# A change to a kernel

A Trainium2 kernel in Tile. Each change is traced through the code before it is run; then its result is given, and at the end why.

## The inputs

From the reference program:

~~~python
D_MODEL = 1024
BATCH = 1
SEQ = 256
DEPTH = 2
GRID_W = 64
CTX_LEN = 256
HEAD_DIM = 64
ROPE_BASE = 10000.0
RMS_EPS = 1e-6
GLA_HEADS = 4
GLA_DK = 32
GLA_DV = 64
GLA_LR = 16
GLA_NORMALIZER = 16.0
GLA_CHUNK = 64
DIFF_HEADS = 4
DIFF_HD = 64
DIFF_QB = 128
NA_HEADS = 4
NA_HD = 64
WIN_R = 8
WIN_C = 16
GLA_QK = GLA_HEADS * GLA_DK
GLA_V = GLA_HEADS * GLA_DV
DIFF_QK = DIFF_HEADS * 2 * DIFF_HD
DIFF_V = DIFF_HEADS * 2 * DIFF_HD
NA_W = NA_HEADS * NA_HD
MIX_WIDTH = GLA_V + DIFF_V + NA_W
IN_NAMES = ('gq', 'gk', 'gv', 'gg', 'gdf', 'gdb', 'dq', 'dk', 'dv', 'nq', 'nk', 'nv')
IN_SIZES = (GLA_QK, GLA_QK, GLA_V, GLA_V, GLA_LR, GLA_LR, DIFF_QK, DIFF_QK, DIFF_V, NA_W, NA_W, NA_W)
IN_COLS = sum(IN_SIZES)
FFN_DENSE = 2816
N_EXPERTS = 8
TOP_K = 2
FFN_EXPERT = 3584
N_DENSE = (DEPTH + 1) // 2
N_MOE = DEPTH // 2
kernel_name = 'hymba_gla_diff_natten_moe_prefix_dit'
_drawn_inputs = setup_inputs
def setup_inputs(seed: int = 0) -> dict:
    key = jax.random.key(seed)
    ks = jax.random.split(key, 24)
    f32 = jnp.float32
    nrm = lambda k, shape, s: jax.random.normal(k, shape, f32) * s
    D = D_MODEL
    return {
        'x': nrm(ks[0], (BATCH, SEQ, D), 1.0),
        'c': nrm(ks[1], (BATCH, D), 1.0),
        'ctx': nrm(ks[2], (BATCH, CTX_LEN, D), 1.0),
        'c_ctx': nrm(ks[3], (D,), 1.0),
        'w_mod': nrm(ks[4], (DEPTH, D, 6 * D), 0.5 * D ** -0.5),
        'b_mod': nrm(ks[5], (DEPTH, 6 * D), 0.01),
        'g_norm1': 1.0 + nrm(ks[6], (DEPTH, D), 0.1),
        'g_norm2': 1.0 + nrm(ks[7], (DEPTH, D), 0.1),
        'w_in': nrm(ks[8], (DEPTH, D, IN_COLS), D ** -0.5),
        'gla_w_dec_up': nrm(ks[9], (DEPTH, 2, GLA_LR, GLA_QK), GLA_LR ** -0.5),
        'gla_b_dec': nrm(ks[10], (DEPTH, 2, GLA_QK), 0.1),
        'gla_g_norm': 1.0 + nrm(ks[11], (DEPTH, GLA_DV), 0.1),
        'diff_lambda': nrm(ks[12], (DEPTH, 4, DIFF_HD), 0.1),
        'diff_g_norm': 1.0 + nrm(ks[13], (DEPTH, 2 * DIFF_HD), 0.1),
        'na_rpb': nrm(ks[14], (DEPTH, NA_HEADS, 2 * WIN_R - 1, 2 * WIN_C - 1), 0.1),
        'w_out': nrm(ks[15], (DEPTH, MIX_WIDTH, D), MIX_WIDTH ** -0.5),
        'w_ffn_gate': nrm(ks[16], (N_DENSE, D, FFN_DENSE), D ** -0.5),
        'w_ffn_up': nrm(ks[17], (N_DENSE, D, FFN_DENSE), D ** -0.5),
        'w_ffn_down': nrm(ks[18], (N_DENSE, FFN_DENSE, D), FFN_DENSE ** -0.5),
        'w_router': nrm(ks[19], (N_MOE, D, N_EXPERTS), D ** -0.5),
        'w_moe_gate': nrm(ks[20], (N_MOE, N_EXPERTS, D, FFN_EXPERT), D ** -0.5),
        'w_moe_up': nrm(ks[21], (N_MOE, N_EXPERTS, D, FFN_EXPERT), D ** -0.5),
        'w_moe_down': nrm(ks[22], (N_MOE, N_EXPERTS, FFN_EXPERT, D), FFN_EXPERT ** -0.5),
        'g_final': 1.0 + nrm(ks[23], (D,), 0.1),
    }
def setup_inputs(seed=0):
    import zlib
    import numpy as np
    out = dict(_drawn_inputs(seed))
    spreads = {}
    factors = {'b_mod': 3.014,
     'gla_b_dec': 6.884,
     'gla_g_norm': 3.104,
     'diff_lambda': 4.234,
     'na_rpb': 33.234}
    for name, (base, spread) in spreads.items():
        noise = np.random.default_rng([zlib.crc32(name.encode()), seed]).standard_normal(out[name].shape)
        drawn = base * np.exp(spread * noise) if base else spread * noise
        out[name] = __import__('jax').numpy.asarray(drawn.astype(out[name].dtype))
    for name, factor in factors.items():
        out[name] = (out[name] * factor).astype(out[name].dtype)
    return out
~~~

## The kernel

This version passes the check below. Parts that the changes do not touch are left out, as marked.

~~~python
import math
from contextlib import ExitStack
import numpy as np
import concourse.bass as bass
import concourse.tile as tile
from concourse import mybir
from concourse.bass import ds, ts
from concourse.masks import make_identity
from concourse._compat import with_exitstack
F32 = mybir.dt.float32
F32R = mybir.dt.float32r
U32 = mybir.dt.uint32
# ... lines 13 to 16 left out
PSUM = bass.MemoryType.PSUM
P = 128
D = 1024
KD = 8
NL = 256
NT = 512
FD = 2816
FE = 3584
NE = 8
# ... lines 26 to 29 left out
NBIG = 4
CAPS = [P] * NBIG + [P // 2] * (NE - NBIG)
LN_EXP = "natural_log_exp_and_others"
# ... lines 33 to 73 left out
    same = (p[:, None] // 64) == (p[None, :] // 64)
# ... lines 75 to 77 left out
def hybrid_backbone_kernel(
# ... lines 79 to 81 left out
    w_router, wm_g, wm_u, wm_d, g_final, k_tab, k_mask, out,
):
# ... lines 84 to 91 left out
    const = ctx.enter_context(tc.tile_pool(name="const", bufs=1))
# ... lines 93 to 98 left out
    res = ctx.enter_context(tc.tile_pool(name="res", bufs=1))
    xT = res.tile([P, KD, NT], F32, name="xT")
    vT = const.tile([P, 2, P], F32, name="vT")
    modT = [const.tile([P, 48, 2], F32, name=f"modT{l}") for l in range(2)]
    Sz = const.tile([P, KD, 32], F32, name="Sz")
    nc.gpsimd.memset(Sz, 0.0)
    big = ExitStack()
    wk = big.enter_context(tc.tile_pool(name="wk", bufs=2))
    hp = big.enter_context(tc.tile_pool(name="hp", bufs=1))
    wp = big.enter_context(tc.tile_pool(name="wp", bufs=2))
    pmm = big.enter_context(tc.tile_pool(name="pmm", bufs=2, space=PSUM))
    ptp = big.enter_context(tc.tile_pool(name="ptp", bufs=2, space=PSUM))
    psc = big.enter_context(tc.tile_pool(name="psc", bufs=4, space=PSUM))
    def tmp(name):
        return wk.tile([P, 512], F32, tag="t", name=name, bufs=8)
    def bank(pool, name):
        return pool.tile([P, 512], F32, tag="b", name=name)
    def load_w(dram, kk, n):
        w32 = wp.tile([P, 2048], F32, tag="w32", name="w32", bufs=3)
        wh = wp.tile([P, 2048], F32R, tag="wh", name="wh", bufs=2)
        wl = wp.tile([P, 2048], F32R, tag="wl", name="wl", bufs=2)
        m = kk * n
        with tc.high_priority(offset=PRI):
            nc.sync.dma_start(w32[:, :m].rearrange("p (k n) -> p k n", n=n), dram)
            act(wh[:, :m], w32[:, :m], AF.Copy)
            tt(wl[:, :m], w32[:, :m], f32(wh[:, :m]), ALU.subtract)
        return (wh[:, :m].rearrange("p (k n) -> p k n", n=n),
                wl[:, :m].rearrange("p (k n) -> p k n", n=n))
    def mm3(ps, stat, mov, first, last):
        (sh, sl), (mh, ml) = stat, mov
        mm(ps, lhsT=sh, rhs=mh, start=first, stop=False)
        mm(ps, lhsT=sh, rhs=ml, start=False, stop=False)
        mm(ps, lhsT=sl, rhs=mh, start=False, stop=last)
    nc.scalar.preload_act_table_set(LN_EXP)
# ... lines 133 to 147 left out
    sp = sps.enter_context(tc.tile_pool(name="sp", bufs=14))
    xld = []
    for t in range(4):
        xld.append(sp.tile([P, D], F32, tag="ld", name="xld"))
        nc.sync.dma_start(xld[t], (x if t < 2 else ctxt)[0, (t % 2) * P:(t % 2) * P + P, :])
    ssq0 = const.tile([P, 4], F32, name="ssq0")
    for t in range(4):
        jk = wp.tile([P, 1024], F32, tag="wmod", name="sqj", bufs=2)
# ... lines 156 to 161 left out
    act(ssq0, ssq0, AF.Ln, bias=eps_t, scale=1.0 / D)
# ... lines 163 to 172 left out
    gfT = vT[:, 0, 56:64]
# ... lines 174 to 180 left out
    def mod_finish(l, c0, ps, n):
        row = tmp("mrow")
        act(row[:, :n], ps[:, :n], AF.Copy)
        pt = bank(ptp, "ptmod")
# ... lines 185 to 187 left out
        mt = modT[l][:, c0 // P:c0 // P + nq, :]
        nc.vector.reduce_sum(mt, pt[:, :n].rearrange("p (q g s) -> p q s g", g=4, s=32)[:, :, 0:2, :], axis=AX.X)
        tt(mt, mt, bmT[l][:, c0 // P:c0 // P + nq].unsqueeze(2).to_broadcast([P, nq, 2]), ALU.add)
    def mod_cols(l, c0, n, pool=None):
        ps = bank(psc, "psmod")
        for k0 in (0, 4):
            if pool:
                w32 = pool.tile([P, D], F32, tag="ld", name="wmod0")
            else:
                w32 = wp.tile([P, 1024], F32, tag="wmod", name="wmod", bufs=2)
# ... lines 198 to 204 left out
    Amod = const.tile([P, 2, 2, KD, 2], F32, name="Amod")
    def make_A(l, n, ks=(0, 2, 4, 6)):
        g = (g1T if n == 0 else g2T)[l]
        o = 8 if n == 0 else 32
        for k in ks:
            a = Amod[:, l, n, k:k + 2]
            nc.vector.tensor_scalar_add(a, modT[l][:, o + k:o + k + 2, :], 1.0)
            tt(a, a, g[:, k:k + 2].unsqueeze(2).to_broadcast([P, 2, 2]), ALU.mult)
    def sumsq(acc, k, W):
# ... lines 214 to 216 left out
        if k == KD - 1:
# ... lines 218 to 220 left out
    def norm_rstd(acc, W):
        ps = bank(psc, "psn")
# ... lines 223 to 225 left out
        act(r[:, :W], ps[:, :W], AF.Ln, bias=eps_t, scale=1.0 / D)
        act(r[:, :W], r[:, :W], AF.Exp, scale=-0.5)
        return r
    def h_tiles():
        return (hp.tile([P, KD, NT], F32R, tag="hH", name="hH"),
                hp.tile([P, KD, NT], F32R, tag="hL", name="hL"))
    def norm_mod(l, n, r, W, h, ks=range(KD)):
        hH, hL = h
        o = 0 if n == 0 else 24
        for k in ks:
            t = tmp("nt")
            for s in range(W // NL):
                cs = slice(s * NL, s * NL + NL)
                sh = modT[l][:, o + k, s:s + 1]
# ... lines 240 to 256 left out
    class FirstProj:
        def __init__(self, l, W):
            self.l, self.W = l, W
        def load(self):
            g32 = tmp("g32")[:, :256]
            g = wk.tile([P, 512], F32R, tag="t", name="gdw", bufs=8)
# ... lines 263 to 266 left out
            self.ws = [(gv[:, 0], gv[:, 1]), load_w(win(self.l, C_GQ, 256), KD, 256)]
            self.ps = [bank(psc, "psp"), bank(pmm, "psp"), bank(pmm, "psp")]
        def load_v(self):
            self.wv = load_w(win(self.l, C_GV, 256), KD, 256)
        def run(self, h, ks):
            for k in ks:
                for i, (w, m0, mw, wc) in enumerate(((self.ws[0], 0, 32, NT), (self.ws[1], 0, P, self.W), (self.ws[1], P, P, NT))):
                    mm3(self.ps[i][:mw, :wc], (w[0][:, k, m0:m0 + mw], w[1][:, k, m0:m0 + mw]),
                        (h[0][:, k, :wc], h[1][:, k, :wc]), k == 0, k == KD - 1)
# ... lines 276 to 278 left out
    def proj_T(l, h, c0, ncols, W, dsts, rev=False, scale=None):
        hH, hL = h
        for b0 in range(0, ncols, 256):
            n = min(256, ncols - b0)
            w = load_w(win(l, c0 + b0, n), KD, n)
            for m0 in range(0, n, P):
# ... lines 285 to 287 left out
                for k in range(KD):
                    mm3(ps[:mw, :wcols], (w[0][:, k, m0:m0 + mw], w[1][:, k, m0:m0 + mw]),
                        (hH[:, k, :wcols], hL[:, k, :wcols]), k == 0, k == KD - 1)
# ... lines 291 to 297 left out
    def proj_tok(l, h, c0, ncols, tiles, dst, w0=None):
        hH, hL = h
        for b0 in range(0, ncols, 256):
            w = w0 or load_w(win(l, c0 + b0, 256), KD, 256)
            for t in tiles:
                ps = bank(pmm, "psq")
                for k in range(KD):
                    mm3(ps[:, :256], (hH[:, k, t * P:(t + 1) * P], hL[:, k, t * P:(t + 1) * P]),
                        (w[0][:, k, :], w[1][:, k, :]), k == 0, k == KD - 1)
                copy_bal(dst[:, t, b0:b0 + 256], ps[:, :256])
    def gla(l, h, fp, gqk, gv, gg, qdt, kit, stl, fill):
# ... lines 309 to 336 left out
        for d in range(2):
# ... lines 338 to 347 left out
            cum = tmp("gc")
# ... lines 349 to 377 left out
            S = None
            st = {}
            us = {}
            for tp in ((2, 0) if d == 0 else (2, 0)):
# ... lines 382 to 392 left out
                for n in order:
                    if n // 4 != tp // 2:
                        continue
                    st[n] = S
                    if n == order[-1]:
                        continue
                    pos = order.index(n)
                    Sn = stl[d][:, pos if full else (0, 1, 0, 2, 3, 4, 5)[pos], :]
                    if S is None:
                        nc.vector.tensor_copy(Sn, us[n])
                    else:
                        stt(Sn, S, dec[:, n:n + 1], us[n], op0=ALU.mult, op1=ALU.add)
                    S = Sn
# ... lines 406 to 409 left out
        for t in qt:
            parts = []
            for d in range(2):
# ... lines 413 to 417 left out
                am = (wk.tile([P, 512], F32, tag="att", name="gat", bufs=4) if d == 0 else tmp("gatb")).rearrange("p (h n) -> p h n", n=P)
# ... lines 419 to 425 left out
        for t in qt:
            po = bank(psc, "pso")
            first = [True, True]
            for d in range(2):
                for par in range(2):
                    n = 2 * t + par
                    if states[d][n] is None:
                        continue
                    mm(po[64 * par:64 * par + 64, :256], lhsT=qd[d][:, n * 64:n * 64 + 64], rhs=states[d][n],
                       start=first[par], stop=False, skip_group_check=True)
                    first[par] = False
# ... lines 437 to 460 left out
    def softmax_rows(ps, W, nsum, pe, col):
        mx = wk.tile([P, 1], F32, tag="mx", name="mx", bufs=6)
# ... lines 463 to 465 left out
        pt = bank(ptp, "ptp")
# ... lines 467 to 472 left out
        ps = [bank(psc, name) for _ in range(2)]
# ... lines 474 to 486 left out
    def diff(l, dq, dk, dv, heads, fill):
        for h in heads:
            for s in range(2 if l == 0 else 1):
# ... lines 490 to 492 left out
                aT = [wk.tile([P, 512], F32, tag="att", name="aT", bufs=4).rearrange("p (k n) -> p k n", n=NL)
                      for _ in range(nk // 2)]
                for qi in range(2):
                    pe = []
                    sm = wk.tile([P, 2], F32, tag="sm", name="sm", bufs=4)
# ... lines 498 to 540 left out
    def na(l, nq, nk_, nv, bias, fill):
        began = False
        for s in range(2 if l == 0 else 1):
# ... lines 544 to 546 left out
            for hp_ in range(2):
                aTs = [[wk.tile([P, 512], F32, tag="att", name="nT", bufs=4).rearrange("p (k n) -> p k n", n=NL)
                        for _ in range(nk // 2)] for _ in range(2)]
                for qi in range(2):
                    ps2 = scores("psn_", nq[:, hp_], nk_[:, hp_], W, s * NL + qi * P, k0)
                    for hh in range(2):
# ... lines 553 to 555 left out
                        sm = wk.tile([P, 2], F32, tag="sm", name="smn", bufs=4)
# ... lines 557 to 561 left out
                if not began:
                    began = True
                    yield
# ... lines 565 to 572 left out
    def residual(ps, l, g0, m, W):
        for s in range(W // NL):
            cs = slice(s * NL, s * NL + NL)
            stt(xT[:, m, cs], ps[:, cs], modT[l][:, g0 + m, s:s + 1], xT[:, m, cs], op0=ALU.mult, op1=ALU.add)
    def mixer(l, h, fp, fill):
# ... lines 578 to 581 left out
        zp = zs.enter_context(tc.tile_pool(name="zp", bufs=1, reuse_waits="tile"))
        zq = zr.enter_context(tc.tile_pool(name="zq", bufs=1, side="right", reuse_waits="tile"))
# ... lines 584 to 618 left out
        next(att)
        proj_tok(l, h, C_NV, 256, range(4), nv)
        fill()
        mH = hp.tile([P, KD, NT], F32R, tag="hH", name="mH")
        mL = hp.tile([P, KD, NT], F32R, tag="hL", name="mL")
# ... lines 624 to 636 left out
        for m2 in range(4):
            w = load_w(w_out[l, :, m2 * 256:m2 * 256 + 256].rearrange("(k p) n -> p k n", p=P), KD, 256)
            for mi in range(2):
                m = 2 * m2 + mi
                ps = bank(pmm, "psw")
                for k in range(KD):
                    mm3(ps[:, :W], (w[0][:, k, mi * P:(mi + 1) * P], w[1][:, k, mi * P:(mi + 1) * P]),
                        (mH[:, k, :W], mL[:, k, :W]), k == 0, k == KD - 1)
# ... lines 645 to 649 left out
    def ffn(h, fill):
        hH, hL = h
        fs = ExitStack()
        fp = fs.enter_context(tc.tile_pool(name="fp", bufs=12))
        acc = None
        for f0, f1 in ((0, 12), (12, 22)):
            gs = []
            for fb in range(f0, f1, 2):
                wg = load_w(wf_g[0, :, fb * P:(fb + 2) * P].rearrange("(k p) n -> p k n", p=P), KD, 256)
                wu = load_w(wf_u[0, :, fb * P:(fb + 2) * P].rearrange("(k p) n -> p k n", p=P), KD, 256)
                for fi in range(2):
                    pg, pu = bank(pmm, "psg"), bank(psc, "psu")
                    ms = slice(fi * P, fi * P + P)
                    for k in range(KD):
                        mm3(pg, (wg[0][:, k, ms], wg[1][:, k, ms]), (hH[:, k, :], hL[:, k, :]), k == 0, k == KD - 1)
                    for k in range(KD):
                        mm3(pu, (wu[0][:, k, ms], wu[1][:, k, ms]), (hH[:, k, :], hL[:, k, :]), k == 0, k == KD - 1)
                    g = tmp("fg")
                    act(g, pg, AF.Silu)
                    tt(g, g, pu, ALU.mult)
# ... lines 670 to 676 left out
            last = f1 == 22
            if last:
                acc = [tmp("nacc")]
            for m in range(KD):
                w = load_w(wf_d[0, f0 * P:f1 * P, m * P:(m + 1) * P].rearrange("(k p) n -> p k n", p=P), nf, P)
                ps = bank(pmm, "psd")
                for j in range(nf):
                    mm3(ps, (w[0][:, j, :], w[1][:, j, :]), gs[j], j == 0, j == nf - 1)
                residual(ps, 0, 40, m, NT)
                if last:
                    sumsq(acc, m, NT)
        fs.close()
        return acc
    def filler(todo, plan):
        plan = list(plan)
        def fill():
            for _ in range(int(plan.pop(0)) if plan else 0):
                if todo:
                    todo.pop(0)()
        return fill
    def pool(name, bufs=1, **kw):
        return ctx.enter_context(tc.tile_pool(name=name, bufs=bufs, reuse_waits="tile", **kw))
# ... lines 699 to 704 stand in the diff
    def ring_tile(nm):
        return mr32.tile([P, 2048], F32, tag=nm, name="e32")
    def convert(i, w32, dram, kk, n, pl):
        wh = pl.tile([P, 2048], F32R, tag="wh", name="eh")
        wl = pl.tile([P, 2048], F32R, tag="wl", name="el")
        w = w32 if len(w32.shape) == 3 else w32.rearrange("p (b n) -> p b n", n=256)
        if len(w32.shape) == 3:
            wv = w.rearrange("p (k h) n -> p k h n", k=kk)
            dv = dram.rearrange("p k (h n) -> p k h n", n=256)
            for hh in range(n // 256):
                nc.sync.dma_start(wv[:, :, hh], dv[:, :, hh])
        else:
            nc.sync.dma_start(w32.rearrange("p (k n) -> p k n", n=n), dram)
        st = 4 if i < 8 else (2 if i in (NE * 42 - 2, NE * 42 - 1) else 8)
        h3 = wh.rearrange("p (b n) -> p b n", n=256)
        l3 = wl.rearrange("p (b n) -> p b n", n=256)
        for a in range(0, 8, st):
            b = slice(a, a + st)
            act(h3[:, b], w[:, b], AF.Copy)
            tt(l3[:, b], w[:, b], f32(h3[:, b]), ALU.subtract)
        return wh, wl
    def prefetch(i):
        nonlocal mpr
        if i == 0:
            mpr = pool("mpr", 2, side="right")
        ready[i] = convert(i, ring_tile(f"r{i}"), wm_g[0, 0, i * 512:(i + 1) * 512, 0:512].rearrange("(k p) n -> p k n", p=P), 4, 512, mpr)
# ... lines 731 to 738 left out
    def start_mods(k0):
        mod_cols(0, P * k0, 256, sp)
        mod_cols(0, D + P * k0, 256, sp)
# ... lines 742 to 768 left out
    wr = const.tile([P, KD, 32], F32, name="wr")
# ... lines 770 to 788 left out
    tc.keep_in_program_order(nc.scalar.preload_act_table_set(LN_EXP))
# ... lines 790 to 797 left out
    fp.load()
    fp.load_v()
    fp.run(h, range(KD))
    acc = mixer(1, h, fp, filler(todo, FILLS[4]))
    fill = filler(todo, FILLS[5])
    make_A(1, 1)
    r = norm_rstd(acc, NL)
    fill()
    assert not todo
    for k in range(KD):
        t = tmp("nt2")[:, :NL]
        stt(t, xT[:, k, :NL], Amod[:, 1, 1, k, 0:1], r[:, :NL], op0=ALU.mult, op1=ALU.mult)
        act(xT[:, k, NL:NT], t, AF.Identity, bias=modT[1][:, 24 + k, 0:1])
    big.close()
    mp = pool("mp")
    mpc = pool("mpc")
# ... lines 814 to 820 stand in the diff
             "c": lambda: mpc.tile([P, 2048], F32, tag="w32", name="e32"),
             "xh": lambda: mp.tile([P, 2048], F32, tag="xeH0", name="e32"),
             "xl": lambda: mp.tile([P, 2048], F32, tag="xeL0", name="e32"),
             "xt": lambda: mp2.tile([P, 2048], F32, tag="xtk", name="e32"),
             "y": lambda: mp2.tile([P, 2048], F32, tag="y", name="e32"),
# ... lines 826 to 832 stand in the diff
    gates = mp.tile([P, 2, NE], F32, name="gates")
    posm = mp.tile([P, 2, NE], F32, name="posm")
    lg = mp.tile([P, 2, NE], F32, name="lg")
    sel = mp.tile([P, 2, NE], F32, name="sel")
    sc1 = mp.tile([P, 4], F32, name="sc1")
    cnt = mp.tile([P, NE], F32, name="cnt")
    posp = mp.tile([P, 2, NE], F32, name="posp")
    gatp = mp.tile([P, 2, NE], F32, name="gatp")
    perm = mp.tile([P, NE, NE], F32, name="perm")
    base = mp.tile([P, NE], F32, name="base")
    ordi = mp.tile([P, NE], I32, name="ordi")
    cnti = mp.tile([P, 1], I32, name="cnti")
    ssq = mp.tile([P, 2], F32, name="ssq")
    rank = mp2.tile([P, 2, NE, 2, NE], F32, name="rank")
    lgT = mp2.tile([P, NL], F32, name="lgT")
    plg = bank(pmt, "plg")
    for k in range(KD):
        g = 32 * (k % 4)
        mm(plg[g:g + 32, :NL], lhsT=wr[:, k, :], rhs=xT[:, k, NL:NT], start=k < 4, stop=k >= 4, skip_group_check=True)
    act(lgT, plg[:, :NL], AF.Copy)
    plt = bank(pmt, "plt")
    for t in range(2):
        nc.tensor.transpose(plt[:, t * P:(t + 1) * P], lgT[:, t * P:(t + 1) * P], ident)
# ... lines 856 to 862 stand in the diff
    nc.vector.reduce_sum(lg, plt[:, 0:2 * P].rearrange("p (t g s) -> p t s g", g=4, s=32)[:, :, 0:NE, :], axis=AX.X)
    a0 = lg.unsqueeze(2).to_broadcast([P, 2, NE, NE])
    a1 = lg.unsqueeze(3).to_broadcast([P, 2, NE, NE])
    tt(rank[:, :, :, 1], a0, a1, ALU.is_equal)
    tt(rank[:, :, :, 1], rank[:, :, :, 1],
       tb("eqlow", tab2, TAB_C).rearrange("p (o a b) -> p o a b", o=1, b=NE).to_broadcast([P, 2, NE, NE]), ALU.mult)
    tt(rank[:, :, :, 0], a0, a1, ALU.is_gt)
    nc.vector.reduce_sum(sel, rank, axis=AX.XY)
    ts_(sel, sel, 1.5, None, op0=ALU.is_lt)
    def split_h(i0, n):
        for t, cs, pt in hts[i0:i0 + n]:
            tc.keep_in_program_order(act(htH[:, t, cs], pt, AF.Copy))
            tc.keep_in_program_order(tt(htL[:, t, cs], pt, f32(htH[:, t, cs]), ALU.subtract))
    split_h(0, 1)
    ppos = bank(pmt, "ppos")
    mm(ppos[:, 0:16], lhsT=tb("triu", tab2, TAB_C), rhs=sel.rearrange("p t e -> p (t e)"), start=True, stop=False,
# ... lines 879 to 881 left out
    def onehots(e0, n, pos):
        return tt(S[:, :, e0:e0 + n, :], tb("iota", tab2, TAB_C).rearrange("p (a b n) -> p a b n", a=1, b=1).to_broadcast([P, 2, n, P]),
           pos[:, :, e0:e0 + n].unsqueeze(3).to_broadcast([P, 2, n, P]), ALU.is_equal)
    def onehots_twice():
        n = NE - NBIG
        it = tb("iota", tab2, TAB_C)[:, 0:P // 2].rearrange("p (a b n) -> p a b n", a=1, b=1).to_broadcast([P, n, 2, P // 2])
        for t in range(2):
            tt(S[:, t, NBIG:NE, :].rearrange("p e (d n) -> p e d n", d=2), it,
               posp[:, t, NBIG:NE].rearrange("p (e a b) -> p e a b", a=1, b=1).to_broadcast([P, n, 2, P // 2]), ALU.is_equal)
    tc.keep_in_program_order(onehots(0, 1, posm))
    split_h(1, 3)
    nc.vector.reduce_max(sc1[:, 0:2], lg, axis=AX.X)
    tt(gates, lg, sc1[:, 0:2].unsqueeze(2).to_broadcast([P, 2, NE]), ALU.subtract)
    act(gates, gates, AF.Exp)
    tt(gates, gates, sel, ALU.mult)
    nc.vector.reduce_sum(sc1[:, 2:4], gates, axis=AX.X)
    nc.vector.reciprocal(sc1[:, 2:4], sc1[:, 2:4])
    tt(gates, gates, sc1[:, 2:4].unsqueeze(2).to_broadcast([P, 2, NE]), ALU.mult)
    xtk = mp2.tile([P, 2, D], F32, tag="xtk", name="xtk")
    ga2b, y32, gfb, ga2s = xT[:, 0:4, NL:NT], xT[:, 4:8, NL:NT], xT[:, 0:4, 0:NL], xT[:, 6:8, 0:NL]
# ... lines 902 to 905 left out
    def order_experts():
# ... lines 907 to 910 left out
        key = mp.tile([P, NE], F32, name="key")
        nc.vector.tensor_copy(key, cnt)
        nc.vector.memset(key[:, 0:1], 2.0 * NL)
        rk = mp.tile([P, NE, 2, NE], F32, name="rk")
# ... lines 915 to 919 left out
        rank1 = mp.tile([P, NE], F32, name="rank1")
# ... lines 921 to 924 left out
        for src, dst in ((posm, posp), (gates, gatp)):
            w = mp.tile([P, 2, NE, NE], F32, tag="pw", name="pw")
# ... lines 927 to 929 left out
    def order_index():
        i8 = tb("iota", tab2, TAB_C)[:, 0:NE]
        capr = tb("cap", tab2, TAB_C)
        w = mp.tile([P, 2, NE, NE], F32, tag="pw", name="pw")
        o = mp.tile([P, NE], F32, name="o")
# ... lines 935 to 940 left out
        over = mp.tile([P, NE], F32, name="over")
        tt(over, cnt, base, ALU.subtract)
        ov = mp.tile([P, 1], F32, name="ov")
# ... lines 944 to 946 left out
    which = {}
    def load_order():
        for p in range(1, NE):
            which[p] = nc.values_load(ordi[0:1, p:p + 1], engines=(mybir.EngineType.SP,), min_val=0, max_val=NE - 1)
    def add_x():
# ... lines 952 to 958 left out
    def row_bc(dst, col):
        for q in range(2):
            pt = bank(pmt, "pbc")
            for k in range(4):
                mm(pt[:, k * P:(k + 1) * P], lhsT=col(4 * q + k).to_broadcast([P, P]), rhs=ident, start=True, stop=True)
            copy_bal(part(dst, q), half(pt))
    def slot32(i):
        if i < len(first):
            nm = first[i]
        else:
            nm = ring.pop(0)
            while i >= until.get(nm, i + 1):
                nm = ring.pop(0)
            ring.append(nm)
        return slots[nm]() if nm in slots else ring_tile(nm)
# ... lines 974 to 980 stand in the diff
    def gather(sl, n, xe, o=0):
        for m in range(0, KD, 2):
            for part, (src, dst) in enumerate(((htH, xe[0]), (htL, xe[1]))):
                pt = bank(pmt, "pga")
                for mi in range(2):
                    for t in range(2):
                        mm(pt[:, mi * n:(mi + 1) * n], lhsT=src[:, t, (m + mi) * P:(m + mi + 1) * P], rhs=sl(t),
                           start=t == 0, stop=t == 1)
                pv = pt[:, :2 * n].rearrange("p (m n) -> p m n", n=n)
                if part == 0:
                    act(dst[:, m:m + 2, o:o + n], pv, AF.Copy)
                else:
                    nc.vector.tensor_copy(dst[:, m:m + 2, o:o + n], pv)
# ... lines 994 to 1000 stand in the diff
                for i, (src, t) in enumerate(((htH, 0), (htL, 0), (htH, 1), (htL, 1))):
                    mm(pt[:, mi * n:(mi + 1) * n], lhsT=src[:, t, (m + mi) * P:(m + mi + 1) * P],
                       rhs=S[:, t, NBIG:NE, 0:P // 2], start=i == 0, stop=i == 3)
            copy_bal(xs[:, m:m + 2, :], pt.rearrange("p (m n) -> p m n", n=n))
        return xs
    def gate_up(w_ap, xe, j, tag):
        ps = pgu.tile([P, 512], F32, tag=tag, name=tag)
        for half in range(2):
            w = load_e(w_ap[half * 512:(half + 1) * 512, j * 512:(j + 1) * 512].rearrange("(k p) n -> p k n", p=P), 4, 512)
            for k in range(4):
                mm3(ps, (xe[0][:, 4 * half + k, :], xe[1][:, 4 * half + k, :]), (w[0][:, k, :], w[1][:, k, :]),
# ... lines 1012 to 1018 stand in the diff
    def g_T(g):
        pt = bank(pmt, "pgt")
        for q in range(4):
            nc.tensor.transpose(pt[:, q * P:(q + 1) * P], g[:, q * P:(q + 1) * P], ident)
        gh = mp2.tile([P, 4, P], F32R, tag="gth", name="gth", bufs=2)
        gl = mp2.tile([P, 4, P], F32R, tag="gtl", name="gtl", bufs=2)
        pv = pt.rearrange("p (q n) -> p q n", n=P)
        act(gh, pv, AF.Copy)
        tt(gl, pv, f32(gh), ALU.subtract)
        return gh, gl
    NJ = FE // 512
    def down(w_ap, gt, j, pds):
        for half in range(2):
            w = load_e(w_ap[j * 512 + half * 256:j * 512 + (half + 1) * 256, :].rearrange("(k p) n -> p k n", p=P), 2, D)
            for k in range(2):
                q = 2 * half + k
                for (sh, mh, a, z) in ((0, 0, True, False), (0, 1, False, False), (1, 0, False, True)):
                    for o in range(2):
                        mm(pds[o], lhsT=gt[sh][:, q, :], rhs=w[mh][:, k, o * 512:(o + 1) * 512],
                           start=a and j == 0 and q == 0, stop=z and j == NJ - 1 and q == 3)
    def down_cols(w_ap, gt, pds, o):
        r0 = (NJ - 1) * 512
        w = load_e(w_ap[r0:r0 + 512, o * 512:(o + 1) * 512].rearrange("(k p) n -> p k n", p=P), 4, 512)
        for q in range(4):
            mm3(pds[o], (gt[0][:, q, :], gt[1][:, q, :]), (w[0][:, q, :], w[1][:, q, :]), False, q == 3)
    def scatter_pre(Sf, gate_col):
        pt = bank(pmt, "pst")
        for t in range(2):
            nc.tensor.transpose(pt[:, t * P:(t + 1) * P], f32(Sf(t)), ident)
        for t in range(2):
            mm(pt[:, 256:257], lhsT=f32(Sf(t)), rhs=gate_col(t), start=t == 0, stop=t == 1)
        ST = mp2.tile([P, 256], F32R, tag="ST", name="ST", bufs=2)
        nc.vector.tensor_copy(ST, pt[:, 0:256])
        gs = mp.tile([P, 1], F32, tag="gs", name="gs", bufs=2)
        nc.vector.tensor_copy(gs, pt[:, 256:257])
        return ST, gs, mp2.tile([P, 2, D], F32R, tag="y", name="yHL")
    def scatter_half(sc, pds, o, first=False):
        ST, gs, yHL = sc
        yo = part(y32, o)
        cs = slice(o * 512, (o + 1) * 512)
        yH, yL = yHL[:, 0, cs], yHL[:, 1, cs]
        stt(yo, half(pds[o]), gs, part(ga2b, o), op0=ALU.mult, op1=ALU.mult)
        act(half(yH), yo, AF.Copy)
        tt(half(yL), yo, half(f32(yH)), ALU.subtract)
        for t in range(2):
            py = bank(pmt, "py")
            mm(py, lhsT=ST[:, t * P:(t + 1) * P], rhs=yH, start=True, stop=False)
            mm(py, lhsT=ST[:, t * P:(t + 1) * P], rhs=yL, start=False, stop=True)
            if first:
# ... lines 1068 to 1074 stand in the diff
            pg = gate_up(wg, xe, j, "pg")
            if prev is not None:
                gt = g_T(prev)
            elif tail:
                tail[0]()
            pu = gate_up(wu, xe, j, "pu")
            g = act_mul(pg, pu)
            if prev is not None:
                if pds is None:
                    pds = [pdn.tile([P, 512], F32, tag=f"pd{o}", name="pd") for o in range(2)]
                down(wd, gt, j - 1, pds)
# ... lines 1086 to 1111 stand in the diff
        w32 = slot32(i)
# ... lines 1113 to 1119 stand in the diff
        def g_Ts(g):
# ... lines 1121 to 1132 stand in the diff
                    q = 2 * hf + k
                    for o in range(2):
                        mm(pd[0][H * o:H * o + H, :], lhsT=gt[:, q, :], rhs=w[:, k, o * 512:(o + 1) * 512],
# ... lines 1136 to 1142 stand in the diff
                for k in range(4):
                    kk = 4 * hf + k
                    for o in range(2):
                        mm(ps[H * o:H * o + H, :], lhsT=xv[:, kk, :], rhs=ws[o][:, k, :], start=kk == 0, stop=kk == KD - 1,
                           skip_group_check=True)
                if hf == 0:
                    if prev is not None:
# ... lines 1150 to 1156 stand in the diff
                down_s(gt, j - 1)
# ... lines 1158 to 1165 stand in the diff
        def t1():
            if end:
                tc.keep_in_program_order(nc.scalar.preload_act_table_set(LN_EXP))
                new_xg()
            down_s(last[0], NJ - 1)
            pt = bank(pmt, "pst")
            for t in range(2):
                nc.tensor.transpose(pt[:, t * P:(t + 1) * P], f32(S[:, t, e, :]), ident)
            for t in range(2):
                mm(pt[:, 256:257], lhsT=f32(S[:, t, e, :]), rhs=gatp[:, t, e:e + 1], start=t == 0, stop=t == 1)
            ST = mp2.tile([P, 256], F32, tag="ST", name="STs", bufs=2)
            nc.vector.tensor_copy(ST, pt[:, 0:256])
            gs = mp.tile([P, 1], F32, tag="gs", name="gs", bufs=2)
            nc.vector.tensor_copy(gs, pt[:, 256:257])
            yo = part(y32, e % 2)
            stt(yo, half(pd[0]), gs, ga2s, op0=ALU.mult, op1=ALU.mult)
            for t in range(2):
                pys = []
                for o in range(2):
                    py = bank(pmt, "py")
                    mm(py, lhsT=ST[H * o:H * o + H, t * P:(t + 1) * P], rhs=yo[H * o:H * o + H], start=True, stop=True)
                    pys.append(py)
                for o in range(2):
                    cs = slice(o * 512, (o + 1) * 512)
                    tt(xtk[:, t, cs], xtk[:, t, cs], pys[o], ALU.add)
            if end:
                for o in range(2):
                    end(o)
        return t0, t1
# ... lines 1195 to 1201 stand in the diff
        for t in range(2):
            xo = half(xtk[:, t, o * 512:(o + 1) * 512])
            act(junk, xo, AF.Square, accum_out=ssq4[:, t, o:o + 1])
            tt(half(xg[:, t, o * 512:(o + 1) * 512]), xo, part(gfb, o), ALU.mult)
    def finish():
        tt(ssq, ssq4[:, :, 0], ssq4[:, :, 1], ALU.add)
        act(ssq, ssq, AF.Ln, bias=eps_t, scale=1.0 / D)
        act(ssq, ssq, AF.Exp, scale=-0.5)
        for t in range(2):
            for o in range(2):
                cs = slice(o * 512, (o + 1) * 512)
                xo = xg[:, t, cs]
                if o == 0:
                    act(xo, xo, AF.Copy, scale=ssq[:, t:t + 1])
                else:
                    nc.vector.tensor_scalar_mul(xo, xo, ssq[:, t:t + 1])
                (nc.scalar if o == 0 else nc.sync).dma_start(out[0, t * P:(t + 1) * P, cs], xo)
    def gather_at(e, n, xe, o=0):
        return gather(lambda t: S[:, t, e:e + n, :].rearrange("p e n -> p (e n)"), n * P, xe, o)
# ... lines 1221 to 1256 stand in the diff
        pc = mp3.tile([P, 2], F32, name="pc")
        gc = mp3.tile([P, 2], F32, name="gc")
        bc = mp3.tile([P, 1], F32, name="bc")
        S2 = mp3.tile([P, 2, P], F32R, name="S2")
        xe2 = xe_tiles(1)
        for blk in range(2):
            with tc.For_i(0, NE, 1) as ei:
                nc.vector.tensor_copy(pc, posm[:, :, ds(ei, 1)].rearrange("p t o -> p (t o)"))
                nc.vector.tensor_copy(gc, gates[:, :, ds(ei, 1)].rearrange("p t o -> p (t o)"))
                nc.vector.tensor_copy(bc, base[:, ds(ei, 1)])
                ts_(pc, pc, bc, float(P * blk), op0=ALU.subtract, op1=ALU.subtract)
                for t in range(2):
                    ts_(S2[:, t, :], tb("iota", tab2, TAB_C), pc[:, t:t + 1], None, op0=ALU.is_equal)
# ... lines 1270 to 1276 stand in the diff
            square(o)
        finish()
_INS = ['x', 'c', 'ctx', 'c_ctx', 'w_mod', 'b_mod', 'g_norm1', 'g_norm2', 'w_in', 'gla_w_dec_up', 'gla_b_dec',
        'gla_g_norm', 'diff_lambda', 'diff_g_norm', 'na_rpb', 'w_out', 'w_ffn_gate', 'w_ffn_up', 'w_ffn_down',
        'w_router', 'w_moe_gate', 'w_moe_up', 'w_moe_down', 'g_final']
_OUTS = [((1, 256, 1024), 'float32')]
def kernel(**inputs):
    import numpy as _np
    import concourse.bacc as _bacc
    import concourse.tile as _tile
    from concourse import mybir as _mybir
    from concourse.bass_utils import run_bass_kernel_spmd as _run
    nc = _bacc.Bacc("TRN2", target_bir_lowering=False, num_devices=1)
    arrays, args = {}, []
    vals = {name: inputs[name] for name in _INS}
    vals['k_tab'], vals['k_mask'] = host_consts()
    for name, v in vals.items():
        a = _np.ascontiguousarray(v)
        arrays[f"in_{name}_dram"] = a
        args.append(nc.dram_tensor(f"in_{name}_dram", a.shape, _mybir.dt.from_np(a.dtype), kind="ExternalInput").ap())
    for i, (shape, dtype) in enumerate(_OUTS):
        dt = _mybir.dt.from_np(_np.dtype(dtype))
        args.append(nc.dram_tensor(f"out_{i}_dram", shape, dt, kind="ExternalOutput").ap())
    with _tile.TileContext(nc) as tc:
        hybrid_backbone_kernel(tc, *args)
# ... lines 1302 to 1304 left out
~~~

## The check

Each version is built for the chip and then run in the instruction-level simulator with its race detector on. The run must end, and the outputs must be finite and agree with the reference within bounds. A version can fail by a data race, a semaphore race, a deadlock, NaN or inf, wrong values, a read of memory that it has not written, or a refusal by the build. The simulator fills memory that was never written with NaN and refuses most reads of bytes that still belong to an earlier tile. Tile gives a tile its slot at its first write; tiles of one tag take their slots in the order in which the code first writes them, while other ready work may be reordered; a deadlock over slots is found when the kernel is built.

## Change 1, to the kernel above

~~~diff
--- before.py
+++ after.py
@@ -699,6 +699,7 @@
     mr32 = mpr = None
     ready = {}
     n_load = [0]
+    n_conv = [0]
     def open_ring():
         nonlocal mr32
         mr32 = pool("mr32", 1, side="right")
@@ -814,7 +815,7 @@
     mp2 = pool("mp2")
     mpw = pool("mpw")
     mp3 = pool("mp3")
-    pgu = pool("pgu", 2, space=PSUM)
+    pgu = pool("pgu", 1, space=PSUM)
     pdn = pool("pdn", 1, space=PSUM)
     pmt = pool("pmt", 2, space=PSUM)
     slots = {"w": lambda: mpw.tile([P, 2048], F32, tag="w32", name="e32"),
@@ -826,7 +827,7 @@
              "xc": lambda: xT[:, :, NL:NT]}
     first = ["r0", "r1", "r2", "w", "c", "r0", "r1", "xh", "xl", "xt", "y", "r2", "xc"]
     ring = ["w", "c", "r0", "r1", "xh", "xl", "xt", "y", "r2", "xc"]
-    until = {"xc": 36, "xt": 42, "y": 42, "xh": 62, "xl": 62}
+    until = {"xc": 26, "xt": 42, "y": 42, "xh": 22}
     htH = mp.tile([P, 2, D], F32R, name="htH")
     htL = mp.tile([P, 2, D], F32R, name="htL")
     S = mp.tile([P, 2, NE, P], F32R, name="S")
@@ -856,7 +857,7 @@
     hts = []
     for q in range(2):
         for t in range(2):
-            pt = pgu.tile([P, 512], F32, tag="pg" if t == 0 else "pu", name="pht")
+            pt = (pgu if q == 0 else pdn).tile([P, 512], F32, tag=(("pg", "pu"), ("pd0", "pd1"))[q][t], name="pht")
             for k in range(4):
                 nc.tensor.transpose(pt[:, k * P:(k + 1) * P], xT[:, 4 * q + k, NL + t * P:NL + (t + 1) * P], ident)
             hts.append((t, slice(q * 512, (q + 1) * 512), pt))
@@ -974,7 +975,8 @@
     def load_e(dram, kk, n):
         i = n_load[0]
         n_load[0] += 1
-        wh, wl = ready[i] if i in ready else convert(i, slot32(i), dram, kk, n, (mpr, mpr, mpc)[i % 3])
+        n_conv[0] += 1
+        wh, wl = ready[i] if i in ready else convert(i, slot32(i), dram, kk, n, (mpr, mpr, mpc)[(n_conv[0] - 1) % 3])
         return wh.rearrange("p (k n) -> p k n", n=n), wl.rearrange("p (k n) -> p k n", n=n)
     def xe_tiles(g):
         return [mp.tile([P, KD, 256], F32R, tag=f"xe{c}{g}", name=f"xe{c}") for c in "HL"]
@@ -994,7 +996,7 @@
         return xe
     def gather_small():
         n = (NE - NBIG) * (P // 2)
-        xs = mp.tile([P, KD, n], F32, tag="xeH1", name="xs")
+        xs = mp.tile([P, KD, n], F32, tag="xeH0", name="xs")
         for m in range(0, KD, 2):
             pt = bank(pmt, "pga")
             for mi in range(2):
@@ -1012,7 +1014,7 @@
                     half == 0 and k == 0, half == 1 and k == 3)
         return ps
     def act_mul(pg, pu):
-        g = mp2.tile([P, 512], F32, tag="eg", name="eg", bufs=2)
+        g = mp2.tile([P, 512], F32, tag="eg", name="eg")
         act(g, pg, AF.Silu)
         tt(g, g, pu, ALU.mult)
         return g
@@ -1068,7 +1070,7 @@
                 copy_bal(xtk[:, t, cs], py)
             else:
                 tt(xtk[:, t, cs], xtk[:, t, cs], py, ALU.add)
-    def expert(xe, wg, wu, wd, Sf, gate_col, tail, hooks=None, first=False, end=None):
+    def expert(xe, wg, wu, wd, Sf, gate_col, tail, first=False):
         pds = None
         prev = None
         for j in range(NJ):
@@ -1086,26 +1088,23 @@
             elif tail:
                 tail[1]()
             prev = g
-            for f in (hooks or {}).get(j, ()):
-                f()
+            yield
         last = []
         def t0():
             last.append(g_T(prev))
         def t1():
-            if end:
-                tc.keep_in_program_order(nc.scalar.preload_act_table_set(LN_EXP))
-                sc = scatter_pre(Sf, gate_col)
-                new_xg()
-                for o in range(2):
-                    down_cols(wd, last[0], pds, o)
-                    scatter_half(sc, pds, o)
-                    end(o)
-                return
             down(wd, last[0], NJ - 1, pds)
             sc = scatter_pre(Sf, gate_col)
             for o in range(2):
                 scatter_half(sc, pds, o, first)
         return t0, t1
+    def run_expert(*args):
+        g = expert(*args)
+        while True:
+            try:
+                next(g)
+            except StopIteration as stop:
+                return stop.value
     def load_raw(dram, kk, n):
         i = n_load[0]
         n_load[0] += 1
@@ -1113,7 +1112,7 @@
         wv = w32.rearrange("p (k n) -> p k n", n=n)
         nc.sync.dma_start(wv, dram)
         return wv
-    def expert_small(xs, wg, wu, wd, e, tail, hooks, end=None):
+    def expert_small(xs, wg, wu, wd, e, tail, end=None):
         H = P // 2
         xv = xs[:, :, (e - NBIG) * H:(e - NBIG + 1) * H]
         pd = [None]
@@ -1121,12 +1120,12 @@
             pt = bank(pmt, "pgt")
             for q in range(4):
                 nc.tensor.transpose(pt[:, q * H:(q + 1) * H], g[0:H, q * P:(q + 1) * P], ident[0:H, 0:H])
-            gt = mp2.tile([P, 4, H], F32, tag="gth", name="gts", bufs=2)
+            gt = mp2.tile([P, 4, H], F32, tag="gts", name="gts")
             copy_bal(gt, pt[:, 0:4 * H].rearrange("p (q n) -> p q n", n=H))
             return gt
         def down_s(gt, j):
             if pd[0] is None:
-                pd[0] = pdn.tile([P, 512], F32, tag=f"pd{e % 2}", name="pds")
+                pd[0] = pdn.tile([P, 512], F32, tag="pds", name="pds")
             for hf in range(2):
                 w = load_raw(wd[j * 512 + hf * 256:j * 512 + (hf + 1) * 256, :].rearrange("(k p) n -> p k n", p=P), 2, D)
                 for k in range(2):
@@ -1136,7 +1135,7 @@
                            start=j == 0 and q == 0, stop=j == NJ - 1 and q == 3, skip_group_check=True)
         prev = None
         for j in range(NJ):
-            ps = pgu.tile([P, 512], F32, tag=("pg", "pu")[j % 2], name="pgs")
+            ps = pgu.tile([P, 512], F32, tag="ps", name="pgs")
             for hf in range(2):
                 ws = [load_raw(w_ap[hf * 512:(hf + 1) * 512, j * 512:(j + 1) * 512].rearrange("(k p) n -> p k n", p=P), 4, 512)
                       for w_ap in (wg, wu)]
@@ -1150,7 +1149,7 @@
                         gt = g_Ts(prev)
                     elif tail:
                         tail[0]()
-            g = mp2.tile([P, 512], F32, tag="eg", name="eg", bufs=2)
+            g = mp2.tile([P, 512], F32, tag="es", name="es")
             act(g[0:H], ps[0:H], AF.Silu)
             tt(g[0:H], g[0:H], ps[H:P], ALU.mult)
             if prev is not None:
@@ -1158,8 +1157,7 @@
             elif tail:
                 tail[1]()
             prev = g
-            for f in (hooks or {}).get(j, ()):
-                f()
+            yield
         last = []
         def t0():
             last.append(g_Ts(prev))
@@ -1195,7 +1193,7 @@
     xg = None
     def new_xg():
         nonlocal xg
-        xg = mp.tile([P, 2, D], F32, tag="xeH0", name="xg")
+        xg = mp.tile([P, 2, D], F32, tag="xeH1", name="xg")
     ssq4 = mp.tile([P, 2, 2], F32, name="ssq4")
     junk = xT[:, 4:6, 0:NL]
     def square(o):
@@ -1221,36 +1219,45 @@
     xes = {}
     x01 = xe_tiles(1)
     gather_at(0, 1, x01)
-    def gather_pair():
-        xes[2] = gather_at(2, 2, xe_tiles(0))
     def gather_rest():
         xes[NBIG] = gather_small()
     def stack_ga2():
         for o in range(2):
             hs = slice(64 * o, 64 * o + 64)
             nc.vector.tensor_copy(ga2s[hs], part(ga2b, o)[hs])
-    plan = {(0, 1): [order_experts], (0, 2): [order_index, lambda: onehots(1, 1, posp)], (0, 4): [lambda: gather_at(1, 1, x01, P), load_order],
-            (0, 6): [lambda: row_bc(ga2b, lambda k: modT[1][:, 40 + k, 0:1])],
-            (1, 1): [lambda: onehots(2, 2, posp)], (1, 4): [gather_pair],
-            (2, 3): [add_x], (2, 5): [stack_ga2],
-            (3, 1): [onehots_twice], (3, 4): [gather_rest],
-            (4, 3): [lambda: row_bc(gfb, lambda k: gfT[:, k:k + 1])]}
-    tail = None
-    for e in range(NE):
+    LAG = 4
+    def weights(e):
         if e == 0:
-            ws = [w[0, 0] for w in (wm_g, wm_u, wm_d)]
-        else:
-            ws = [w[0, ds(which[e], 1)].rearrange("o a b -> (o a) b") for w in (wm_g, wm_u, wm_d)]
-        hooks = {j: f for (ee, j), f in plan.items() if ee == e}
-        if e >= NBIG:
-            tail = expert_small(xes[NBIG], *ws, e, tail, hooks, square if e == NE - 1 else None)
-            continue
-        xe, h = (x01, e * P) if e < 2 else (xes[2], (e - 2) * P)
-        xv = (xe[0][:, :, h:h + P], xe[1][:, :, h:h + P])
-        gt_ = gates if e == 0 else gatp
-        tail = expert(xv, *ws, lambda t, e=e: S[:, t, e, :], lambda t, e=e, g=gt_: g[:, t, e:e + 1], tail, hooks, e == 0)
-    tail[0]()
-    tail[1]()
+            return [w[0, 0] for w in (wm_g, wm_u, wm_d)]
+        return [w[0, ds(which[e], 1)].rearrange("o a b -> (o a) b") for w in (wm_g, wm_u, wm_d)]
+    def full_ones():
+        tail = None
+        for e in range(NBIG):
+            h = e % 2 * P
+            xv = (x01[0][:, :, h:h + P], x01[1][:, :, h:h + P])
+            gt_ = gates if e == 0 else gatp
+            tail = yield from expert(xv, *weights(e), lambda t, e=e: S[:, t, e, :], lambda t, e=e, g=gt_: g[:, t, e:e + 1], tail, e == 0)
+        tail[0]()
+        tail[1]()
+    def small_ones():
+        tail = None
+        for e in range(NBIG, NE):
+            tail = yield from expert_small(xes[NBIG], *weights(e), e, tail, square if e == NE - 1 else None)
+        tail[0]()
+        tail[1]()
+    after = {0: [order_experts], 1: [order_index], 2: [onehots_twice], 3: [gather_rest, load_order],
+             4: [lambda: row_bc(ga2b, lambda k: modT[1][:, 40 + k, 0:1]), lambda: onehots(1, 3, posp)],
+             5: [lambda: gather_at(1, 1, x01, P)],
+             8: [add_x], 9: [stack_ga2], 10: [lambda: gather_at(2, 1, x01, 0)], 17: [lambda: gather_at(3, 1, x01, P)],
+             16: [lambda: row_bc(gfb, lambda k: gfT[:, k:k + 1])]}
+    bigs, smalls = full_ones(), small_ones()
+    for i in range(NBIG * NJ + LAG):
+        next(bigs, None)
+        if i >= LAG:
+            next(smalls, None)
+        for f in after.get(i, ()):
+            f()
+    next(smalls, None)
     finish()
     cv = nc.values_load(cnti[0:1, 0:1], min_val=0, max_val=NL)
     with tc.If(cv > 0):
@@ -1270,7 +1277,7 @@
                 gather(lambda t: S2[:, t, :], P, xe2)
                 xv = (xe2[0][:, :, 0:P], xe2[1][:, :, 0:P])
                 sq_ = lambda w: w[0, ds(ei, 1)].rearrange("o a b -> (o a) b")
-                for f in expert(xv, sq_(wm_g), sq_(wm_u), sq_(wm_d), lambda t: S2[:, t, :], lambda t: gc[:, t:t + 1], None):
+                for f in run_expert(xv, sq_(wm_g), sq_(wm_u), sq_(wm_d), lambda t: S2[:, t, :], lambda t: gc[:, t:t + 1], None):
                     f()
         new_xg()
         for o in range(2):
~~~

### Trace

1. The diff, hunk by hunk:
 - `n_conv = [0]` is a new Python counter.
 - `pgu` goes from 2 buffers to 1.
 - `until` gets new limits: "xc" 26, "xh" 22, and no limit for "xl".
 - The four `pht` tiles go to pg, pu, pd0, pd1.
 - `load_e` picks the wh/wl pool by `n_conv`.
 - `xs` moves from tag xeH1 to xeH0.
 - `eg` drops to 1 buffer.
 - `expert` and `expert_small` become generators. Hooks go, `end` stays only on the small one, and `run_expert` drives the overflow loop.
 - Small experts get their own tags gts, pds, ps, es.
 - `xg` moves from xeH0 to xeH1.
 - The driver interleaves four full experts and four small ones with LAG 4. The one-hots and gathers move into `after`.

2. PSUM. pgu holds pg, pu, ps with one buffer each. pdn holds pd0, pd1, pds with one each. pmt holds tag b with two. 3 + 3 + 2 = 8 banks, the full 16 KiB per partition. It fits exactly.

3. SBUF growth. eg goes from 2 x 2048 to 2048 bytes, and es adds 2048. gts is 4*64*4 = 1024 bytes. xeH0, xeL0, xeH1 and xeL1 all existed. Net growth is 1 KiB per partition. The constant tables are left out, so the total cannot be formed.

4. Generator plumbing. `tail = yield from expert(...)` receives `return t0, t1`. `run_expert` passes seven arguments, matching `xe, wg, wu, wd, Sf, gate_col, tail`, and takes `stop.value`. `expert_small(xes[NBIG], *weights(e), e, tail, square...)` matches its seven parameters. The loop has 28 + 4 = 32 trips. `bigs` yields on i = 0..27 and runs its last tail at i = 28. `smalls` yields on i = 4..31, and the last `next(smalls, None)` runs its tail. Nothing is left unissued.

5. Load numbering. A full step takes 4 loads at j = 0 and 6 afterwards, so i = 0 has 0-3, i = 1 has 4-9, i = 2 has 10-15, i = 3 has 16-21. At i = 4 the full expert takes 22-27 and the small one 28-31. i = 5 takes 32-43, i = 6 takes 44-55. At i = 7 expert 1 takes four loads and the tail of expert 0 two, 56-61.

6. Ring by hand. `first` covers 0-12, with 12 on xc. Then 13 w, 14 c, 15 r0, 16 r1, 17 xh, 18 xl, 19 xt, 20 y, 21 r2, 22 xc, 23 w, 24 c, 25 r0, 26 r1. At 27 xh is dropped and xl is used. 28 xt, 29 y, 30 r2. At 31 xc is dropped and w is used. 36 is xt, 37 y, 43 xl. At 44 xt and y are dropped, giving r2. Six slots remain: w, c, r0, r1, xl, r2.

7. Can `load_raw` meet the three-dimensional xc, which `"p (k n) -> p k n"` cannot split? The first raw load is 28, and xc is last used at 22 by `convert`, which has the 3-D branch. It cannot.

8. Does xs collide with xh? `gather_rest` runs after i = 3, past load 21. The last xeH0 load tile is 17, whose conversion is already traced. No later load names xh, so xs keeps the slot to the end.

9. xl now stays in the ring. It takes tag xeL0. The only other user was `xe_tiles(0)`, and that call is removed. `xe_tiles(1)` uses the 1 tags. The slot is free for the ring.

10. xc bytes against ga2b and y32, all in `xT[:, :, NL:NT]`. `row_bc(ga2b...)` comes after i = 4, that is, after load 31. y32 is first written at i = 7. Load 22 was converted before either. Tile orders the write after the conversion's reads of xT.

11. xtk and y. The last xt load is 36 and the last y load 37, both in i = 5. xtk is first written by expert 0's `copy_bal(xtk...)` at i = 7, through `first`. `add_x` follows at 8. The first small tail adds at i = 11. No add can precede the copy.

12. Lower half of xT. `add_x` at 8 comes before `stack_ga2` at 9, which writes planes 6:8, and gfb at 16 writes 0:4. The body of add_x is left out, but its place relative to these writes matches the old order. ga2s is first read by the small tail at i = 11. junk uses 4:6 only at the end. ga2b is written at 4 and first read at 7.

13. Expert inputs. `order_experts` after 0 writes posp and gatp. `order_index` follows after 1. `onehots_twice` after 2 fills S[4:8], and `gather_small` after 3 reads it. `load_order` after 3 fills `which` before `weights(4)` at i = 4 and `weights(1)` at i = 7. `onehots(1, 3, posp)` after 4 fills S[1:4] before `gather_at(1, 1, x01, P)` after 5.

14. Reuse of x01. Expert 0 reads columns 0:128 on i = 0..6, expert 2 rewrites them after 10 and reads from 14. Expert 1 reads 128:256 on 7..13, expert 3 rewrites them after 17 and reads from 21. Each rewrite follows its old readers in program order and precedes the new ones. The old paired gather is not needed.

15. Single-buffer tags: can a tile need its slot while an older one is still to be read? In `expert`, `g_T(prev)` comes before `act_mul` writes eg, and at j = 0 `tail[0]()` does the same for the previous expert. pg and pu are read by `act_mul` before the next `gate_up`. pd0 and pd1 are next taken at j = 1, after `tail[1]()` at j = 0 read them. In the small expert `g_Ts(prev)` comes at hf == 0 before es is rewritten. gts is used by `down_s(gt, j - 1)` in the same step. pds is retaken at j = 1 after the tail. The pht tiles are all consumed by `split_h(0, 1)` and `split_h(1, 3)` before expert 0 takes pg, pu or pd0. No cycle over slots.

16. wh and wl. Raw loads take no wh, so `n_conv` keeps the mpr, mpr, mpc turn over converted loads only. Each wh is consumed by the matmuls right after its load, so any turn would be free of a cycle. The special `st` at NE * 42 - 2 meets only raw loads, harmlessly.

17. PSUM collisions. The PSUM page of the Trainium skill warns that two engines in one bank and quadrant collide. In pgu and pdn, interleaved full and small work uses distinct tags and so distinct banks, and Tile orders accesses within each tile. `first_mm` of ps cannot clear the bits of pg or pu, since zero regions end with the bank. ps and pds each still hold two halves at partitions 0 and 64, in different quadrants.

18. End of the main path. `new_xg()` takes xeH1 after x01[0]'s last reads at i = 27. The full experts' last scatter is at i = 28 and the small tail comes after i = 31, so `square` sees a complete xtk. In the overflow block xe2 takes xeH1 after xg, whose last readers are the output DMAs in `finish`. The next `new_xg()` comes after the loops that read xe2. Each occupant's last access precedes the next one's first write.

19. Weighing. No fault was reached. The riskiest new access is the write of xs into xeH0 while the ring still runs. It is closed by `"xh": 22` against the first load of i = 4 being 22. Next is the raw path meeting xc, closed by the limit 26 against first raw load 28. The 1 KiB of gts against unseen tables remains the main uncertainty. The forecast is a pass.

Verdict before the run: it passes the check (chance of passing: 80 in 100).

### Result

The version passed the check. It also gave the right result on a Trainium2 chip.

## Why change 1 passed

A near version deadlocked:

~~~text
DeadlockException: Deadlock detected!
Tile e32_8667 (needed by I-8670, InstDMACopy from kernel.py::717) is waiting for a slot of tag 'xeH0' of pool 'mp' (bufs=1); all of that tag's slots are held by xs_8452.
Tile e32_8963 (needed by I-8966, InstDMACopy from kernel.py::717) is waiting for a slot of tag 'r1' of pool 'mr32' (bufs=1); all of that tag's slots are held by e32_8812.
Tile e32_8884 (needed by I-8885, InstDMACopy from kernel.py::1111) is waiting for a slot of tag 'w32' of pool 'mpw' (bufs=1); all of that tag's slots are held by e32_8745.
[cut]
~~~

From that version to this one:

~~~diff
--- before.py
+++ after.py
@@ -700,4 +700,5 @@
     ready = {}
     n_load = [0]
+    n_conv = [0]
     def open_ring():
         nonlocal mr32
@@ -827,5 +828,5 @@
     first = ["r0", "r1", "r2", "w", "c", "r0", "r1", "xh", "xl", "xt", "y", "r2", "xc"]
     ring = ["w", "c", "r0", "r1", "xh", "xl", "xt", "y", "r2", "xc"]
-    until = {"xc": 36, "xt": 42, "y": 42, "xh": 48}
+    until = {"xc": 26, "xt": 42, "y": 42, "xh": 22}
     htH = mp.tile([P, 2, D], F32R, name="htH")
     htL = mp.tile([P, 2, D], F32R, name="htL")
@@ -975,5 +976,6 @@
         i = n_load[0]
         n_load[0] += 1
-        wh, wl = ready[i] if i in ready else convert(i, slot32(i), dram, kk, n, (mpr, mpr, mpc)[i % 3])
+        n_conv[0] += 1
+        wh, wl = ready[i] if i in ready else convert(i, slot32(i), dram, kk, n, (mpr, mpr, mpc)[(n_conv[0] - 1) % 3])
         return wh.rearrange("p (k n) -> p k n", n=n), wl.rearrange("p (k n) -> p k n", n=n)
     def xe_tiles(g):
~~~

The place most easily broken is tag `xeH0`. `gather_rest` writes `xs = mp.tile([P, KD, n], F32, tag="xeH0", name="xs")` after i = 3, after load 21, and the small experts read it to the end. Any later ring load named "xh" would need that one slot. `until = {"xc": 26, "xt": 42, "y": 42, "xh": 22}` drops "xh" at its next turn, load 27, and load 17 is its last use.

In the near version `"xh": 48` keeps it, so load 27, a converted load, takes `xeH0` again. Its tile waits for `xs`; `xs` is freed only after small experts whose own loads come later in the ring. That fits the message: `e32_8667` waits on `xeH0`, held by `xs_8452`, and the waits on `r1` and `w32` likely follow from it. The rule comes from the message and the slot rule in the check: a tile with a one-buffer tag waits until its holder is released.

`"xc": 26` guards a second place. With the near limits, load 32 would be "xc" again, after `row_bc(ga2b...)` had written into `xT[:, 0:4, NL:NT]`. That load's effect was not run. No run isolates the `n_conv` edit.

The trace in hindsight. The forecast was right. Step 8 decided it, with the ring count of step 6: last "xh" load 17, dropped at 27, `xs` traced after load 21. Recounted, these agree, as do loads 22-27 and 28-31 for i = 4. Step 12 rested on the left-out body of `add_x`, and step 3 could form no total; the pass settles the space doubt for the build. Step 16's claim that any wh/wl turn would be free of a cycle stays untested, since the near version changed both that turn and the limits.

To carry over. When a long-lived tile is moved onto a single-buffer tag that a load ring also uses, count the ring by hand and check that no load after the tile's first write names that tag; recount the other limits too, because dropping one name shifts the rest.
